# A change to a kernel

A Trainium2 kernel in Tile. Each change is traced through the code before it is run; then its result is given, and at the end why.

## The inputs

From the reference program:

~~~python
D_MODEL = 1024
BATCH = 1
SEQ = 256
DEPTH = 1
D_FF = 2816
A_HEADS = 8
A_HEAD_DIM = 64
A_WIDTH = A_HEADS * A_HEAD_DIM
MOBA_BLOCK = 256
MOBA_TOPK = 3
Q_CHUNK = 64
G_GROUPS = 8
G_CHUNK = 128
G_WIDTH = 512
G_GROUP_DIM = G_WIDTH // G_GROUPS
IN_WIDTH = 3 * A_WIDTH + 2 * G_WIDTH
N_BRANCHES = 2
EPS = 1e-6
kernel_name = "hybrid_moba_gmlp_macaron_block"
_drawn_inputs = setup_inputs
def setup_inputs(seed: int = 0) -> dict:
    key = jax.random.key(seed)
    ks = jax.random.split(key, 24)
    L, D = DEPTH, D_MODEL
    def w(k, shape, fan_in, mult=1.0):
        return jax.random.normal(k, shape, jnp.float32) * (mult * fan_in ** -0.5)
    def gain(k, shape):
        return 1.0 + 0.05 * jax.random.normal(k, shape, jnp.float32)
    def bias(k, shape, s=0.02):
        return s * jax.random.normal(k, shape, jnp.float32)
    return {
        "x": jax.random.normal(ks[0], (BATCH, SEQ, D), jnp.float32),
        "ffn1_norm": gain(ks[1], (L, D)),
        "ffn1_w_gate": w(ks[2], (L, D, D_FF), D),
        "ffn1_w_up": w(ks[3], (L, D, D_FF), D),
        "ffn1_w_down": w(ks[4], (L, D_FF, D), D_FF),
        "mix_norm": gain(ks[5], (L, D)),
        "w_in": w(ks[6], (L, D, IN_WIDTH), D),
        "gmlp_ln_g": gain(ks[7], (L, G_WIDTH)),
        "gmlp_ln_b": bias(ks[8], (L, G_WIDTH)),
        "gmlp_w_s": w(ks[9], (L, G_GROUPS, G_CHUNK, G_CHUNK), G_CHUNK, 0.5),
        "gmlp_b_s": 1.0 + bias(ks[10], (L, G_GROUPS, G_CHUNK), 0.05),
        "w_branch_attn": w(ks[11], (L, A_WIDTH, D), A_WIDTH),
        "w_branch_gmlp": w(ks[12], (L, G_WIDTH, D), G_WIDTH),
        "w_gate": w(ks[13], (L, D, N_BRANCHES * D), D),
        "b_gate": bias(ks[14], (L, N_BRANCHES * D)),
        "w_out": w(ks[15], (L, D, D), D),
        "ffn2_norm": gain(ks[16], (L, D)),
        "ffn2_w_gate": w(ks[17], (L, D, D_FF), D),
        "ffn2_w_up": w(ks[18], (L, D, D_FF), D),
        "ffn2_w_down": w(ks[19], (L, D_FF, D), D_FF),
        "final_norm": gain(ks[20], (D,)),
    }
def setup_inputs(seed=0):
    import zlib
    import numpy as np
    out = dict(_drawn_inputs(seed))
    spreads = {}
    factors = {'gmlp_ln_g': 8.0,
     'gmlp_ln_b': 34.678,
     'gmlp_b_s': 3.592,
     'b_gate': 8.0,
     'ffn2_norm': 3.061}
    for name, (base, spread) in spreads.items():
        noise = np.random.default_rng([zlib.crc32(name.encode()), seed]).standard_normal(out[name].shape)
        drawn = base * np.exp(spread * noise) if base else spread * noise
        out[name] = __import__('jax').numpy.asarray(drawn.astype(out[name].dtype))
    for name, factor in factors.items():
        out[name] = (out[name] * factor).astype(out[name].dtype)
    return out
~~~

## The kernel

This version passes the check below.

~~~python
from contextlib import ExitStack
import numpy as np
import concourse.bass as bass
import concourse.tile as tile
from concourse import mybir
from concourse._compat import with_exitstack
from concourse.masks import make_identity
F32 = mybir.dt.float32
F32R = mybir.dt.float32r
BF16 = mybir.dt.bfloat16
AF = mybir.ActivationFunctionType
ALU = mybir.AluOpType
AX = mybir.AxisListType
PSUM = bass.MemoryType.PSUM
P = 128
D = 1024
S = 256
NT = S // P
DFF = 2816
KB = D // P
FB = DFF // P
HEADS = 8
HD = 64
AW = HEADS * HD
GG = 8
GW = 512
EPS = 1e-6
UC = 256
RING = 5
RAW = 3
LOOK = 3
STAGED = 4
WARM = 14
CUTS0 = (0, 1, 2, 4, 6, 8)
CUTS1 = (0, 2, 4, 8)
@with_exitstack
def block_kernel(ctx, tc, t, out):
    nc = tc.nc
    consts = ctx.enter_context(tc.tile_pool(name="consts", bufs=1))
    rawp = ctx.enter_context(tc.tile_pool(name="rawp", bufs=RAW))
    wp = ctx.enter_context(tc.tile_pool(name="wp", bufs=RING))
    act = ctx.enter_context(tc.tile_pool(name="act", bufs=1))
    tmp = ctx.enter_context(tc.tile_pool(name="tmp", bufs=2))
    small = ctx.enter_context(tc.tile_pool(name="small", bufs=4))
    psum = ctx.enter_context(tc.tile_pool(name="psum", bufs=8, space=PSUM))
    def bank(name):
        return psum.tile([P, 512], F32, tag="ps", name=name)
    h = act.tile([P, NT, D], F32, tag="h", name="h")
    def norm_gain(ap, name):
        gb = consts.tile([P, ap.shape[-1]], F32, tag="gain", name=name)
        nc.sync.dma_start(gb, ap.to_broadcast([P, ap.shape[-1]]))
        return gb
    x0 = consts.tile([P, KB + S], F32, name="x0")
    nc.sync.dma_start(x0, t["xT"][:, :KB + S])
    ident = consts.tile([P, P], F32, name="ident")
    make_identity(nc, ident)
    nhalf = consts.tile([P, 1], F32, name="nhalf")
    nc.vector.memset(nhalf, -0.5)
    eps = consts.tile([P, 1], F32, name="eps")
    nc.vector.memset(eps, EPS)
    warm = small.tile([P, 1], F32, tag="warm", name="warm", bufs=1)
    nc.scalar.activation(warm, nhalf, AF.Silu)
    zeros = small.tile([P, S], BF16, tag="zeros", name="zeros", bufs=1)
    nc.vector.memset(zeros, 0.0)
    wps = bank("warm")
    for i in range(WARM):
        nc.tensor.matmul(wps[:, :S], zeros[:, :P], zeros, start=True, stop=True)
    units = []
    def add_units(name, n):
        first = len(units)
        units.extend((name, i) for i in range(n))
        return first
    NF = DFF // UC
    f1 = len(units)
    for u in range(NF):
        add_one = [("f1g", u), ("f1u", u)]
        units.extend(add_one)
    f1d = add_units("f1d", FB // 2)
    mv = add_units("v", 2)
    mgv = add_units("gv", 2)
    mq = add_units("qk", 4)
    mu = add_units("u", 2)
    mg = add_units("gate", 8)
    mb = len(units)
    for i in range(2):
        units.extend([("ba", i), ("bg", i)])
    mo = add_units("out", 4)
    f2 = len(units)
    for u in range(NF):
        units.extend([("f2g", u), ("f2u", u)])
    f2d = add_units("f2d", FB // 2)
    parts = {}
    loaded = [0]
    staging = [act.tile([P, FB, S], F32, tag=f"aT{p}", name=f"stage{p}") for p in "hl"]
    def stage(i, k, n):
        return staging[i // 2][:, i % 2 * KB + k:i % 2 * KB + k + n, :]
    def load_to(n, before=None):
        while loaded[0] < min(n, len(units)):
            i = loaded[0]
            loaded[0] += 1
            name, u = units[i]
            src = t[name][u]
            a, b = src.shape[1:]
            wh = wp.tile([P, a, b], F32R, tag="wh", name=f"wh{i}")
            wl = wp.tile([P, a, b], F32R, tag="wl", name=f"wl{i}")
            cuts = CUTS0 if i == 0 else CUTS1 if i == 1 else (0, a // 2, a)
            for k, end in zip(cuts, cuts[1:]):
                step = end - k
                if before:
                    before(k, step)
                raw = (stage(i, k, step) if i < STAGED else
                       rawp.tile([P, step, b], F32, tag="raw", name=f"raw{i}_{k}"))
                nc.sync.dma_start(raw, src[:, k:k + step, :])
                split(wh[:, k:k + step, :], wl[:, k:k + step, :], raw)
            parts[i] = wh, wl
    def unit(i):
        load_to(i + 1 + LOOK)
        return parts[i]
    def mm3(ps, st, mv_, first, last):
        (sh, sl), (mh, ml) = st, mv_
        nc.tensor.matmul(ps, sh, mh, start=first, stop=False)
        nc.tensor.matmul(ps, sh, ml, start=False, stop=False)
        nc.tensor.matmul(ps, sl, mh, start=False, stop=last)
    def split(hi, lo, src):
        nc.scalar.copy(hi, src)
        nc.vector.tensor_sub(lo, src, hi.bitcast(F32))
    def alloc_T(name, tags):
        return [tuple(act.tile([P, 4, S], F32R, tag=f"{tag}{p}", name=f"{name}{c}{p}") for p in "hl")
                for c, tag in enumerate(tags)]
    def block_of(nT, k):
        return nT[k // 4][0][:, k % 4, :], nT[k // 4][1][:, k % 4, :]
    def put_T(nT, src, j, half):
        ps = bank(f"tr{j}{half}")
        for b in range(4):
            nc.tensor.transpose(ps[:, b * P:(b + 1) * P], src[:, b * P:(b + 1) * P], ident)
        tk = slice(j * P, (j + 1) * P)
        split(nT[half][0][:, :, tk], nT[half][1][:, :, tk], ps.rearrange("p (b t) -> p b t", b=4))
    def gained(hh, gain, j, half):
        sl = slice(half * 512, half * 512 + 512)
        hg = tmp.tile([P, 512], F32, tag="hg", name=f"hg{j}{half}")
        nc.vector.tensor_mul(hg, hh[:, j, sl], gain[:, sl])
        return hg
    sums = {}
    def square_sum(hh, j, hf, name):
        if hf == 0:
            sums[name, j] = small.tile([P, 2], F32, tag="ss", name=f"ss{name}{j}")
        sq = tmp.tile([P, 512], BF16, tag="sq", name=f"sq{name}{j}{hf}", bufs=1)
        nc.scalar.activation(sq, hh[:, j, hf * 512:(hf + 1) * 512], AF.Square,
                             accum_out=sums[name, j][:, hf:hf + 1])
    def rstd_of(j, name):
        ss = sums.pop((name, j))
        ms = small.tile([P, 1], F32, tag="ms", name=f"ms{name}{j}")
        nc.vector.tensor_add(ms, ss[:, 0:1], ss[:, 1:2])
        nc.vector.tensor_scalar(ms, ms, 1.0 / D, EPS, op0=ALU.mult, op1=ALU.add)
        r = small.tile([P, 1], F32, tag="rstd", name=f"rstd{name}{j}")
        nc.gpsimd.tensor_tensor(r, ms, nhalf, op=ALU.pow)
        return r
    def rows_of(rs, name):
        ps = bank(f"rows{name}")
        for j in range(NT):
            nc.tensor.transpose(ps[:, j * P:(j + 1) * P], rs[j].to_broadcast([P, P]), ident)
        r = small.tile([P, S], F32, tag="rows", name=f"rowsb{name}", bufs=2)
        nc.scalar.copy(r, ps[:, :S])
        return r
    def by_weights(ps, i, nT, blk, kb=KB, k0=0, cols=None):
        wh, wl = unit(i)
        c = slice(blk * P, (blk + 1) * P)
        for k in range(kb):
            mm3(ps, (wh[:, k, c], wl[:, k, c]), block_of(nT, k0 + k), k == 0, k == kb - 1)
    def by_tokens(ps, i, nT, j):
        wh, wl = unit(i)
        tk = slice(j * P, (j + 1) * P)
        for k in range(KB):
            mm3(ps, tuple(p[:, tk] for p in block_of(nT, k)), (wh[:, k, :], wl[:, k, :]), k == 0, k == KB - 1)
    HALVES = ((0, 512), (512, 512))
    def down(i0, n_units, part_of, scale, hh, name, done, put=None, following=(), cuts=(HALVES, HALVES)):
        acc = {(j, c0): bank(f"acc{name}{j}{c0}") for j in range(NT) for c0, n in cuts[j]}
        K = 2 * n_units
        def part(i, kk, j, c0, n):
            wh, wl = unit(i0 + i)
            tk = slice(j * P, (j + 1) * P)
            k = 2 * i + kk
            c = slice(c0, c0 + n)
            mm3(acc[j, c0][:, :n], tuple(p[:, tk] for p in part_of(k)), (wh[:, kk, c], wl[:, kk, c]),
                k == 0, k == K - 1)
        for i in range(n_units - 2):
            for kk in range(2):
                for j in range(NT):
                    for c0, n in cuts[j]:
                        part(i, kk, j, c0, n)
        for j in range(NT):
            for hf, (c0, n) in enumerate(cuts[j]):
                for i in range(n_units - 2, n_units):
                    for kk in range(2):
                        part(i, kk, j, c0, n)
                sl = slice(c0, c0 + n)
                nc.vector.scalar_tensor_tensor(hh[:, j, sl], acc[j, c0][:, :n],
                                               scale, hh[:, j, sl], op0=ALU.mult, op1=ALU.add)
                done(hh, j, hf)
                if put and j == 1:
                    if hf == 0:
                        put(0, 0)
                        put(0, 1)
                    else:
                        for q in range(2):
                            put(1, q)
                            following[q]()
    def ffn_alloc(name):
        aT = (act.tile([P, FB, S], F32R, tag="aTh", name=f"{name}h"),
              act.tile([P, FB, S], F32R, tag="aTl", name=f"{name}l"))
        return aT, lambda k: (aT[0][:, k, :], aT[1][:, k, :])
    def gate_up(aT, ps, rows, name, f):
        gu = tmp.tile([P, 2, S], F32, tag="gu", name=f"gu{name}{f}")
        nc.vector.tensor_mul(gu, ps.rearrange("p (two t) -> p two t", two=2),
                             rows[:, None, :].to_broadcast([P, 2, S]))
        sg = tmp.tile([P, S], F32, tag="s", name=f"sg{name}{f}")
        nc.scalar.activation(sg, gu[:, 0, :], AF.Silu)
        a = tmp.tile([P, S], F32, tag="a", name=f"a{name}{f}")
        nc.vector.tensor_mul(a, sg, gu[:, 1, :])
        split(aT[0][:, f, :], aT[1][:, f, :], a)
    def ffn_blocks(i0, aT, nT, rows, name, fs):
        for f in fs:
            ps = bank(f"{name}gu{f}")
            by_weights(ps[:, :S], i0 + 2 * (f // 2), nT, f % 2)
            by_weights(ps[:, S:], i0 + 2 * (f // 2) + 1, nT, f % 2)
            gate_up(aT, ps, rows, name, f)
    nT = alloc_T("n1", ("nA", "nB"))
    xT = [act.tile([P, 4, S], F32, tag=f"nC{p}", name=f"xT{p}") for p in "hl"]
    def load_x(k, n):
        k0 = k % 4
        hi, lo = (p[:, k0:k0 + n, :] for p in nT[k // 4])
        if k:
            xk = xT[k // 4][:, k0:k0 + n, :]
            c = KB + k * S
            nc.sync.dma_start(xk, t["xT"][:, c:c + n * S].rearrange("p (k t) -> p k t", k=n))
        else:
            xk = x0[:, None, KB:]
        for q in range(n):
            g = x0[:, k + q:k + q + 1]
            nc.scalar.activation(hi[:, q, :], xk[:, q, :], AF.Identity, scale=g)
            nc.vector.scalar_tensor_tensor(lo[:, q, :], xk[:, q, :], g, hi[:, q, :].bitcast(F32),
                                           op0=ALU.mult, op1=ALU.subtract)
    load_to(1, load_x)
    load_to(STAGED)
    for j in range(NT):
        nc.sync.dma_start(h[:, j, :], t["x"][j * P:(j + 1) * P, :])
    aT, aT_block = ffn_alloc("f1")
    first = [bank(f"f1gu{f}") for f in range(4)]
    for i in range(4):
        wh, wl = unit(f1 + i)
        for k in range(KB):
            for b in range(2):
                c = slice(b * P, (b + 1) * P)
                mm3(first[i // 2 * 2 + b][:, i % 2 * S:(i % 2 + 1) * S], (wh[:, k, c], wl[:, k, c]),
                    block_of(nT, k), k == 0, k == KB - 1)
    rs = []
    for j in range(NT):
        for hf in range(2):
            square_sum(h, j, hf, "1")
        rs.append(rstd_of(j, "1"))
    rows = rows_of(rs, "1")
    for f, ps in enumerate(first):
        gate_up(aT, ps, rows, "f1", f)
    ffn_blocks(f1, aT, nT, rows, "f1", range(4, FB))
    gain2 = norm_gain(t["mix_norm"], "gain2")
    bgate = consts.tile([P, 2 * KB], F32, name="bgate")
    nc.sync.dma_start(bgate, t["b_gate"])
    bs = consts.tile([P, GG // 2, P], F32, name="bs")
    for two in range(2):
        nc.sync.dma_start(bs[two * HD:(two + 1) * HD],
                            t["b_s"][two:two + 1].to_broadcast([HD, GG // 2, P]))
    wsT = consts.tile([P, GG, P], F32, name="wsT")
    nc.sync.dma_start(wsT, t["w_sT"])
    nc.gpsimd.affine_select(out=wsT, in_=wsT, compare_op=ALU.is_ge, fill=0.0, base=0,
                            pattern=[[0, GG], [1, P]], channel_multiplier=-1)
    mask = consts.tile([P, P], F32, name="mask")
    nc.gpsimd.memset(mask, 0.0)
    nc.gpsimd.affine_select(out=mask, in_=mask, compare_op=ALU.is_ge, fill=-3.0e38,
                            base=0, pattern=[[-1, P]], channel_multiplier=1)
    nT2 = alloc_T("n2", ("nA", "nB"))
    rs2 = {}
    def to_norm(nT, gain, rs, name):
        hg = {}
        def done(new, j, hf):
            hg[j, hf] = gained(new, gain, j, hf)
            square_sum(new, j, hf, name)
            if hf:
                rs[j] = rstd_of(j, name)
        return done, lambda j, hf: put_T(nT, hg.pop((j, hf)), j, hf)
    pv = [None, None]
    def value(j, u):
        if u == 0:
            pv[j] = bank(f"pv{j}")
        by_tokens(pv[j][:, u * UC:(u + 1) * UC], mv + u, nT2, j)
    done, put = to_norm(nT2, gain2, rs2, "2")
    down(f1d, FB // 2, aT_block, 0.5, h, "h1", done, put,
         (lambda: value(0, 0), lambda: value(0, 1)))
    gain3 = norm_gain(t["ffn2_norm"], "gain3")
    mix_a = act.tile([P, FB, S], F32, tag="aTh", name="mix_a")
    mix_b = act.tile([P, FB, S], F32, tag="aTl", name="mix_b")
    gates = mix_a[:, :2 * KB, :]
    gv = mix_a[:, 2 * KB:2 * KB + 4, :].rearrange("p (j a) t -> p j (a t)", j=NT)
    va = mix_b[:, 0:4, :].rearrange("p (j a) t -> p j (a t)", j=NT)
    uT = mix_b[:, 4:8, :]
    lng = mix_a[:, 20:22, :].rearrange("p a t -> p (a t)")
    lnb = mix_b[:, 20:22, :].rearrange("p a t -> p (a t)")
    nc.sync.dma_start(lng, t["ln_g"].to_broadcast([P, GW]))
    nc.sync.dma_start(lnb, t["ln_b"].to_broadcast([P, GW]))
    prob = [mix_b[:, 8:12, :].rearrange("p a (b n) -> p (a b) n", b=2), mix_b[:, 12:20, :]]
    for u in range(2):
        value(1, u)
    for j in range(NT):
        nc.vector.tensor_scalar(va[:, j, :], pv[j], rs2[j], None, op0=ALU.mult)
    pgv = [bank(f"pgv{j}") for j in range(NT)]
    for u in range(2):
        for j in range(NT):
            by_tokens(pgv[j][:, u * UC:(u + 1) * UC], mgv + u, nT2, j)
    rows2 = rows_of(rs2, "2")
    for j in range(NT):
        nc.scalar.activation(gv[:, j, :], pgv[j], AF.Gelu_apprx_tanh, scale=rs2[j])
    def layer_norm(j):
        st = small.tile([P, 6], F32, tag="st", name=f"st{j}")
        nc.vector.bn_stats(st, gv[:, j, :])
        mvr = small.tile([P, 2], F32, tag="mvr", name=f"mvr{j}")
        nc.vector.bn_aggr(mvr, st)
        ve = small.tile([P, 1], F32, tag="ve", name=f"ve{j}")
        nc.vector.tensor_scalar(ve, mvr[:, 1:2], EPS, None, op0=ALU.add)
        r = small.tile([P, 1], F32, tag="lnr", name=f"lnr{j}")
        nc.gpsimd.tensor_tensor(r, ve, nhalf, op=ALU.pow)
        nc.vector.tensor_scalar(gv[:, j, :], gv[:, j, :], mvr[:, 0:1], r, op0=ALU.subtract, op1=ALU.mult)
        nc.vector.tensor_mul(gv[:, j, :], gv[:, j, :], lng)
        nc.vector.tensor_add(gv[:, j, :], gv[:, j, :], lnb)
    qT = act.tile([P, HEADS // 2, S], F32, tag="nCh", name="qT")
    kT = act.tile([P, HEADS // 2, S], F32, tag="nCl", name="kT")
    for f in range(8):
        pq = bank(f"pq{f}")
        by_weights(pq[:, :S], mq + f // 2, nT2, f % 2)
        nc.vector.tensor_mul((qT if f < 4 else kT)[:, f % 4, :], pq[:, :S], rows2)
    for j in range(NT):
        layer_norm(j)
    for f in range(4):
        pu = bank(f"pu{f}")
        by_weights(pu[:, :S], mu + f // 2, nT2, f % 2)
        us = tmp.tile([P, S], F32, tag="us", name=f"uz{f}")
        nc.vector.tensor_mul(us, pu[:, :S], rows2)
        nc.scalar.activation(uT[:, f, :], us, AF.Gelu_apprx_tanh)
    for j in range(NT):
        n = (j + 1) * P
        per = 512 // n
        pr = prob[j]
        pr2 = pr.rearrange("p (a two) n -> p a two n", two=2)
        for a0 in range(0, HEADS // 2, per):
            pair = [bank(f"sc{j}{a0}{two}") for two in range(2)]
            for a in range(per):
                for two in range(2):
                    r = slice(two * HD, (two + 1) * HD)
                    nc.tensor.matmul(pair[two][:, a * n:(a + 1) * n], qT[r, a0 + a, j * P:(j + 1) * P],
                                     kT[r, a0 + a, :n], start=True, stop=True)
            for two in range(2):
                ps = pair[two].rearrange("p (a n) -> p a n", a=per)
                to = pr2[:, a0:a0 + per, two, :]
                if j:
                    nc.scalar.copy(to[:, :, :n - P], ps[:, :, :n - P])
                nc.vector.tensor_add(to[:, :, n - P:], ps[:, :, n - P:],
                                     mask[:, None, :].to_broadcast([P, per, P]))
        mx = small.tile([P, HEADS], F32, tag="mx", name=f"mx{j}")
        nc.vector.tensor_reduce(mx, pr, axis=AX.X, op=ALU.max)
        nm = small.tile([P, HEADS], F32, tag="nm", name=f"nm{j}")
        nc.vector.tensor_scalar(nm, mx, -(HD ** -0.5), None, op0=ALU.mult)
        sm = small.tile([P, HEADS], F32, tag="sm", name=f"sm{j}")
        for hd in range(HEADS):
            nc.scalar.activation(pr[:, hd, :], pr[:, hd, :], AF.Exp, bias=nm[:, hd:hd + 1],
                                 scale=HD ** -0.5, accum_out=sm[:, hd:hd + 1])
        ri = small.tile([P, HEADS], F32, tag="ri", name=f"ri{j}")
        nc.vector.reciprocal(ri, sm)
        for hd in range(HEADS):
            nc.vector.tensor_scalar(pr[:, hd, :], pr[:, hd, :], ri[:, hd:hd + 1], None, op0=ALU.mult)
    def gate_block(f):
        pg = bank(f"pgate{f}")
        by_weights(pg[:, :S], mg + f // 2, nT2, f % 2)
        gz = tmp.tile([P, S], F32, tag="s", name=f"gz{f}")
        nc.vector.tensor_mul(gz, pg[:, :S], rows2)
        nc.scalar.activation(gates[:, f, :], gz, AF.Sigmoid, bias=bgate[:, f:f + 1])
    aoT, gmT = alloc_T("ag", ("nC", "nD"))
    def turn(hp):
        pk0, pk1 = bank(f"pk0{hp}"), bank(f"pk1{hp}")
        for a in range(2):
            hd = 2 * hp + a
            nc.tensor.transpose(pk0[:, a * S:a * S + P], prob[0][:, hd, :], ident)
            nc.tensor.transpose(pk0[:, a * S + P:a * S + S], prob[1][:, hd, :P], ident)
            nc.tensor.transpose(pk1[:, a * P:a * P + P], prob[1][:, hd, P:], ident)
        t0 = tmp.tile([P, 512], F32, tag="hg", name=f"pT0{hp}")
        nc.scalar.copy(t0, pk0)
        t1 = tmp.tile([P, S], F32, tag="a", name=f"pT1{hp}")
        nc.vector.tensor_copy(t1, pk1[:, :S])
        return t0, t1
    def attend(hp, t0, t1):
        po = bank(f"po{hp}")
        for a in range(2):
            hd = 2 * hp + a
            r = slice(a * HD, (a + 1) * HD)
            nc.tensor.matmul(po[r, :S], va[:, 0, hd * HD:(hd + 1) * HD], t0[:, a * S:(a + 1) * S],
                             start=True, stop=False)
            nc.tensor.matmul(po[r, P:S], va[:, 1, hd * HD:(hd + 1) * HD], t1[:, a * P:(a + 1) * P],
                             start=False, stop=True)
        split(aoT[0][:, hp, :], aoT[1][:, hp, :], po[:, :S])
    def spatial(gp):
        ps = bank(f"mix{gp}")
        for j in range(NT):
            for a in range(2):
                g = 2 * gp + a
                nc.tensor.matmul(ps[a * HD:(a + 1) * HD, j * P:(j + 1) * P],
                                 gv[:, j, g * HD:(g + 1) * HD], wsT[:, g, :], start=True, stop=True)
        m = tmp.tile([P, NT, P], F32, tag="s", name=f"mixb{gp}")
        nc.vector.tensor_add(m, ps[:, :S].rearrange("p (j i) -> p j i", j=NT),
                             bs[:, gp:gp + 1, :].to_broadcast([P, NT, P]))
        m2 = tmp.tile([P, S], F32, tag="us", name=f"gm{gp}")
        nc.vector.tensor_mul(m2, m.rearrange("p j i -> p (j i)"), uT[:, gp, :])
        split(gmT[0][:, gp, :], gmT[1][:, gp, :], m2)
    for f in range(2 * KB):
        if f >= 7 and f % 2 == 1 and f < 15:
            turned = turn((f - 7) // 2)
        gate_block(f)
        if f >= 8 and f % 2 == 0:
            attend(f // 2 - 4, *turned)
        if f % 2 == 1 and f < 8:
            spatial(f // 2)
    mT = alloc_T("mg", ("nA", "nB"))
    for f in range(KB):
        i = mb + 2 * (f // 4)
        pa, pg = bank(f"pa{f}"), bank(f"pgm{f}")
        by_weights(pa[:, :S], i, [aoT], f % 4, kb=4)
        by_weights(pg[:, :S], i + 1, [gmT], f % 4, kb=4)
        m0 = tmp.tile([P, S], F32, tag="s", name=f"m0{f}")
        nc.vector.tensor_mul(m0, pa[:, :S], gates[:, f, :])
        m1 = tmp.tile([P, S], F32, tag="us", name=f"m1{f}")
        nc.vector.tensor_mul(m1, pg[:, :S], gates[:, KB + f, :])
        m2 = tmp.tile([P, S], F32, tag="a", name=f"m2{f}")
        nc.vector.tensor_add(m2, m0, m1)
        split(*block_of(mT, f), m2)
    nT3 = alloc_T("n3", ("nC", "nD"))
    rs3 = {}
    pgu = [[None, None], [None, None]]
    def first_columns(j, i):
        pgu[j][i] = bank(f"f2{'gu'[i]}{j}")
        by_tokens(pgu[j][i][:, :UC], f2 + i, nT3, j)
    done, put = to_norm(nT3, gain3, rs3, "3")
    down(mo, 4, lambda k: block_of(mT, k), 1.0, h, "h2", done, put,
         (lambda: first_columns(0, 0), lambda: first_columns(0, 1)))
    gain4 = norm_gain(t["final_norm"], "gain4")
    aT, aT_block = ffn_alloc("f2")
    for i in range(2):
        first_columns(1, i)
    rows = rows_of(rs3, "3")
    a0 = []
    for j in range(NT):
        s = tmp.tile([P, UC], F32, tag="s", name=f"s{j}")
        nc.scalar.activation(s, pgu[j][0][:, :UC], AF.Silu, scale=rs3[j])
        a0.append(tmp.tile([P, UC], F32, tag="us", name=f"a0{j}"))
        nc.vector.scalar_tensor_tensor(a0[j], pgu[j][1][:, :UC], rs3[j], s, op0=ALU.mult, op1=ALU.mult)
    ffn_blocks(f2, aT, nT3, rows, "f2", [2])
    for j in range(NT):
        pt = bank(f"f2t{j}")
        for b in range(2):
            nc.tensor.transpose(pt[:, b * P:(b + 1) * P], a0[j][:, b * P:(b + 1) * P], ident)
        tk = slice(j * P, (j + 1) * P)
        split(aT[0][:, 0:2, tk], aT[1][:, 0:2, tk], pt[:, :UC].rearrange("p (b t) -> p b t", b=2))
    ffn_blocks(f2, aT, nT3, rows, "f2", range(3, FB))
    last_cuts = (HALVES, ((0, 512), (512, 256), (768, 256)))
    ms, o = {}, {}
    def done3(new, j, i):
        c0, n = last_cuts[j][i]
        sl = slice(c0, c0 + n)
        if i == 0:
            o[j] = act.tile([P, D], F32, tag=f"n{'CD'[j]}h", name=f"o{j}")
        ss = small.tile([P, 1], F32, tag="ss", name=f"ss4{j}{i}")
        sq = tmp.tile([P, 512], BF16, tag="sq", name=f"sq4{j}{i}", bufs=1)
        nc.scalar.activation(sq[:, :n], new[:, j, sl], AF.Square, scale=D ** -0.5, accum_out=ss)
        nc.vector.tensor_mul(o[j][:, sl], new[:, j, sl], gain4[:, sl])
        m = small.tile([P, 1], F32, tag="ms", name=f"ms4{j}{i}")
        nc.gpsimd.tensor_add(m, ss, ms[j] if i else eps)
        ms[j] = m
        if c0 + n < D:
            return
        r = small.tile([P, 1], F32, tag="rstd", name=f"rstd4{j}")
        nc.gpsimd.tensor_tensor(r, m, nhalf, op=ALU.pow)
        y, rows = o[j], slice(j * P, (j + 1) * P)
        if j == 0:
            nc.scalar.activation(y[:, :512], y[:, :512], AF.Copy, scale=r)
            nc.gpsimd.tensor_mul(y[:, 512:], y[:, 512:], r.to_broadcast([P, 512]))
        else:
            nc.vector.tensor_scalar(y[:, :256], y[:, :256], r, None, op0=ALU.mult)
            nc.scalar.activation(y[:, 256:512], y[:, 256:512], AF.Copy, scale=r)
            nc.vector.tensor_scalar(y[:, 512:], y[:, 512:], r, None, op0=ALU.mult)
        nc.sync.dma_start(out[rows, :512], y[:, :512])
        nc.sync.dma_start(out[rows, 512:], y[:, 512:])
    down(f2d, FB // 2, aT_block, 0.5, h, "h3", done3, cuts=last_cuts)
def _packed(inputs):
    def cols(w, k, c):
        kk, n = w.shape
        return w.reshape(kk // P, P, n // c, c).transpose(2, 1, 0, 3)
    def rows(w):
        kk, n = w.shape
        return w.reshape(kk // (2 * P), 2, P, n).transpose(0, 2, 1, 3)
    a = {k: np.asarray(v) for k, v in inputs.items()}
    w_in = a["w_in"][0]
    got = {
        "x": a["x"][0],
        "xT": np.concatenate([a["ffn1_norm"][0].reshape(KB, P).T,
                              a["x"][0].reshape(S, KB, P).transpose(2, 1, 0).reshape(P, -1)], 1),
        "f1g": cols(a["ffn1_w_gate"][0], D, UC), "f1u": cols(a["ffn1_w_up"][0], D, UC),
        "f1d": rows(a["ffn1_w_down"][0]),
        "f2g": cols(a["ffn2_w_gate"][0], D, UC), "f2u": cols(a["ffn2_w_up"][0], D, UC),
        "f2d": rows(a["ffn2_w_down"][0]),
        "qk": cols(w_in[:, :2 * AW], D, UC), "v": cols(w_in[:, 2 * AW:3 * AW], D, UC),
        "u": cols(w_in[:, 3 * AW:3 * AW + GW], D, UC), "gv": cols(w_in[:, 3 * AW + GW:], D, UC),
        "gate": cols(a["w_gate"][0], D, UC),
        "ba": cols(a["w_branch_attn"][0], AW, 512), "bg": cols(a["w_branch_gmlp"][0], GW, 512),
        "out": rows(a["w_out"][0]),
        "mix_norm": a["mix_norm"], "ffn2_norm": a["ffn2_norm"],
        "final_norm": a["final_norm"][None],
        "ln_g": a["gmlp_ln_g"], "ln_b": a["gmlp_ln_b"],
        "b_gate": a["b_gate"][0].reshape(2 * KB, P).T,
        "b_s": a["gmlp_b_s"][0].reshape(GG // 2, 2, P).transpose(1, 0, 2),
        "w_sT": a["gmlp_w_s"][0].transpose(2, 0, 1),
    }
    return {k: np.ascontiguousarray(v) for k, v in got.items()}
def kernel(**inputs):
    import concourse.bacc as bacc
    from concourse.bass_utils import run_bass_kernel_spmd
    nc = bacc.Bacc("TRN2", target_bir_lowering=False, num_devices=1)
    arrays, t = {}, {}
    for name, a in _packed(inputs).items():
        arrays[f"in_{name}"] = a
        t[name] = nc.dram_tensor(f"in_{name}", a.shape, mybir.dt.from_np(a.dtype), kind="ExternalInput").ap()
    out = nc.dram_tensor("out_dram", (S, D), F32, kind="ExternalOutput").ap()
    with tile.TileContext(nc) as tc:
        with tc.manual_schedule(engines={mybir.EngineType.PE, mybir.EngineType.SP}):
            block_kernel(tc, t, out)
    r = run_bass_kernel_spmd(nc, [arrays], core_ids=[0])
    return r.results[0]["out_dram"].reshape(1, S, D)
~~~

## The check

Each version is built for the chip and then run in the instruction-level simulator with its race detector on. The run must end, and the outputs must be finite and agree with the reference within bounds. A version can fail by a data race, a semaphore race, a deadlock, NaN or inf, wrong values, a read of memory that it has not written, or a refusal by the build. The simulator fills memory that was never written with NaN and refuses most reads of bytes that still belong to an earlier tile. Tile gives a tile its slot at its first write; tiles of one tag take their slots in the order in which the code first writes them, while other ready work may be reordered; a deadlock over slots is found when the kernel is built.

## Change 1, to the kernel above

~~~diff
--- before.py
+++ after.py
@@ -50,7 +50,7 @@
         gb = consts.tile([P, ap.shape[-1]], F32, tag="gain", name=name)
         nc.sync.dma_start(gb, ap.to_broadcast([P, ap.shape[-1]]))
         return gb
-    x0 = consts.tile([P, KB + S], F32, name="x0")
+    x0 = h[:, 0, :KB + S]
     nc.sync.dma_start(x0, t["xT"][:, :KB + S])
     ident = consts.tile([P, P], F32, name="ident")
     make_identity(nc, ident)
@@ -101,8 +101,7 @@
             name, u = units[i]
             src = t[name][u]
             a, b = src.shape[1:]
-            wh = wp.tile([P, a, b], F32R, tag="wh", name=f"wh{i}")
-            wl = wp.tile([P, a, b], F32R, tag="wl", name=f"wl{i}")
+            w = wp.tile([P, a, 2, b], F32R, tag="w", name=f"w{i}")
             cuts = CUTS0 if i == 0 else CUTS1 if i == 1 else (0, a // 2, a)
             for k, end in zip(cuts, cuts[1:]):
                 step = end - k
@@ -111,30 +110,46 @@
                 raw = (stage(i, k, step) if i < STAGED else
                        rawp.tile([P, step, b], F32, tag="raw", name=f"raw{i}_{k}"))
                 nc.sync.dma_start(raw, src[:, k:k + step, :])
-                split(wh[:, k:k + step, :], wl[:, k:k + step, :], raw)
-            parts[i] = wh, wl
+                split(w[:, k:k + step, 0, :], w[:, k:k + step, 1, :], raw)
+            parts[i] = w
     def unit(i):
         load_to(i + 1 + LOOK)
         return parts[i]
+    def mm_side(ps, st, both, first, last):
+        sh, sl = st
+        n = both.shape[-1]
+        m = both.rearrange("p two n -> p (two n)")
+        def low():
+            nc.tensor.matmul(ps[:, n:], sl, both[:, 0, :], start=False, stop=False)
+        if last:
+            low()
+        nc.tensor.matmul(ps, sh, m, start=first, stop=last)
+        if not last:
+            low()
     def mm3(ps, st, mv_, first, last):
         (sh, sl), (mh, ml) = st, mv_
         nc.tensor.matmul(ps, sh, mh, start=first, stop=False)
         nc.tensor.matmul(ps, sh, ml, start=False, stop=False)
         nc.tensor.matmul(ps, sl, mh, start=False, stop=last)
+    def collect(to, ps):
+        lo = tmp.tile([P, S], F32, tag="lo", name="lo")
+        nc.scalar.copy(lo, ps[:, S:])
+        nc.vector.tensor_add(to, ps[:, :S], lo)
     def split(hi, lo, src):
         nc.scalar.copy(hi, src)
         nc.vector.tensor_sub(lo, src, hi.bitcast(F32))
     def alloc_T(name, tags):
-        return [tuple(act.tile([P, 4, S], F32R, tag=f"{tag}{p}", name=f"{name}{c}{p}") for p in "hl")
-                for c, tag in enumerate(tags)]
+        return [act.tile([P, 4, 2, S], F32R, tag=tag, name=f"{name}{c}") for c, tag in enumerate(tags)]
+    def both_of(nT, k):
+        return nT[k // 4][:, k % 4]
     def block_of(nT, k):
-        return nT[k // 4][0][:, k % 4, :], nT[k // 4][1][:, k % 4, :]
+        return both_of(nT, k)[:, 0, :], both_of(nT, k)[:, 1, :]
     def put_T(nT, src, j, half):
         ps = bank(f"tr{j}{half}")
         for b in range(4):
             nc.tensor.transpose(ps[:, b * P:(b + 1) * P], src[:, b * P:(b + 1) * P], ident)
         tk = slice(j * P, (j + 1) * P)
-        split(nT[half][0][:, :, tk], nT[half][1][:, :, tk], ps.rearrange("p (b t) -> p b t", b=4))
+        split(nT[half][:, :, 0, tk], nT[half][:, :, 1, tk], ps.rearrange("p (b t) -> p b t", b=4))
     def gained(hh, gain, j, half):
         sl = slice(half * 512, half * 512 + 512)
         hg = tmp.tile([P, 512], F32, tag="hg", name=f"hg{j}{half}")
@@ -159,29 +174,31 @@
         ps = bank(f"rows{name}")
         for j in range(NT):
             nc.tensor.transpose(ps[:, j * P:(j + 1) * P], rs[j].to_broadcast([P, P]), ident)
-        r = small.tile([P, S], F32, tag="rows", name=f"rowsb{name}", bufs=2)
+        r = small.tile([P, S], F32, tag="rows", name=f"rowsb{name}", bufs=1)
         nc.scalar.copy(r, ps[:, :S])
         return r
-    def by_weights(ps, i, nT, blk, kb=KB, k0=0, cols=None):
-        wh, wl = unit(i)
+    def by_weights(name, i, nT, blk, kb=KB):
+        ps, w = bank(name), unit(i)
         c = slice(blk * P, (blk + 1) * P)
         for k in range(kb):
-            mm3(ps, (wh[:, k, c], wl[:, k, c]), block_of(nT, k0 + k), k == 0, k == kb - 1)
-    def by_tokens(ps, i, nT, j):
-        wh, wl = unit(i)
+            mm_side(ps, (w[:, k, 0, c], w[:, k, 1, c]), both_of(nT, k), k == 0, k == kb - 1)
+        return ps
+    def by_tokens(name, i, nT, j):
+        ps, w = bank(name), unit(i)
         tk = slice(j * P, (j + 1) * P)
         for k in range(KB):
-            mm3(ps, tuple(p[:, tk] for p in block_of(nT, k)), (wh[:, k, :], wl[:, k, :]), k == 0, k == KB - 1)
+            mm_side(ps, tuple(p[:, tk] for p in block_of(nT, k)), w[:, k], k == 0, k == KB - 1)
+        return ps
     HALVES = ((0, 512), (512, 512))
     def down(i0, n_units, part_of, scale, hh, name, done, put=None, following=(), cuts=(HALVES, HALVES)):
         acc = {(j, c0): bank(f"acc{name}{j}{c0}") for j in range(NT) for c0, n in cuts[j]}
         K = 2 * n_units
         def part(i, kk, j, c0, n):
-            wh, wl = unit(i0 + i)
+            w = unit(i0 + i)
             tk = slice(j * P, (j + 1) * P)
             k = 2 * i + kk
             c = slice(c0, c0 + n)
-            mm3(acc[j, c0][:, :n], tuple(p[:, tk] for p in part_of(k)), (wh[:, kk, c], wl[:, kk, c]),
+            mm3(acc[j, c0][:, :n], tuple(p[:, tk] for p in part_of(k)), (w[:, kk, 0, c], w[:, kk, 1, c]),
                 k == 0, k == K - 1)
         for i in range(n_units - 2):
             for kk in range(2):
@@ -209,10 +226,8 @@
         aT = (act.tile([P, FB, S], F32R, tag="aTh", name=f"{name}h"),
               act.tile([P, FB, S], F32R, tag="aTl", name=f"{name}l"))
         return aT, lambda k: (aT[0][:, k, :], aT[1][:, k, :])
-    def gate_up(aT, ps, rows, name, f):
-        gu = tmp.tile([P, 2, S], F32, tag="gu", name=f"gu{name}{f}")
-        nc.vector.tensor_mul(gu, ps.rearrange("p (two t) -> p two t", two=2),
-                             rows[:, None, :].to_broadcast([P, 2, S]))
+    def gate_up(aT, gu, rows, name, f):
+        nc.vector.tensor_mul(gu, gu, rows[:, None, :].to_broadcast([P, 2, S]))
         sg = tmp.tile([P, S], F32, tag="s", name=f"sg{name}{f}")
         nc.scalar.activation(sg, gu[:, 0, :], AF.Silu)
         a = tmp.tile([P, S], F32, tag="a", name=f"a{name}{f}")
@@ -220,47 +235,48 @@
         split(aT[0][:, f, :], aT[1][:, f, :], a)
     def ffn_blocks(i0, aT, nT, rows, name, fs):
         for f in fs:
-            ps = bank(f"{name}gu{f}")
-            by_weights(ps[:, :S], i0 + 2 * (f // 2), nT, f % 2)
-            by_weights(ps[:, S:], i0 + 2 * (f // 2) + 1, nT, f % 2)
-            gate_up(aT, ps, rows, name, f)
+            gu = tmp.tile([P, 2, S], F32, tag="gu", name=f"gu{name}{f}")
+            for i in range(2):
+                collect(gu[:, i, :], by_weights(f"{name}{'gu'[i]}{f}", i0 + 2 * (f // 2) + i, nT, f % 2))
+            gate_up(aT, gu, rows, name, f)
     nT = alloc_T("n1", ("nA", "nB"))
-    xT = [act.tile([P, 4, S], F32, tag=f"nC{p}", name=f"xT{p}") for p in "hl"]
+    xT = act.tile([P, KB, S], F32, tag="nC", name="xT")
     def load_x(k, n):
-        k0 = k % 4
-        hi, lo = (p[:, k0:k0 + n, :] for p in nT[k // 4])
         if k:
-            xk = xT[k // 4][:, k0:k0 + n, :]
+            xk = xT[:, k:k + n, :]
             c = KB + k * S
             nc.sync.dma_start(xk, t["xT"][:, c:c + n * S].rearrange("p (k t) -> p k t", k=n))
         else:
             xk = x0[:, None, KB:]
         for q in range(n):
             g = x0[:, k + q:k + q + 1]
-            nc.scalar.activation(hi[:, q, :], xk[:, q, :], AF.Identity, scale=g)
-            nc.vector.scalar_tensor_tensor(lo[:, q, :], xk[:, q, :], g, hi[:, q, :].bitcast(F32),
+            hi, lo = block_of(nT, k + q)
+            nc.scalar.activation(hi, xk[:, q, :], AF.Identity, scale=g)
+            nc.vector.scalar_tensor_tensor(lo, xk[:, q, :], g, hi.bitcast(F32),
                                            op0=ALU.mult, op1=ALU.subtract)
     load_to(1, load_x)
     load_to(STAGED)
     for j in range(NT):
         nc.sync.dma_start(h[:, j, :], t["x"][j * P:(j + 1) * P, :])
     aT, aT_block = ffn_alloc("f1")
-    first = [bank(f"f1gu{f}") for f in range(4)]
+    first = act.tile([P, 4, 2, S], F32, tag="nD", name="first")
     for i in range(4):
-        wh, wl = unit(f1 + i)
+        w = unit(f1 + i)
+        ps = [bank(f"f1{'gu'[i % 2]}{i // 2 * 2 + b}") for b in range(2)]
         for k in range(KB):
             for b in range(2):
                 c = slice(b * P, (b + 1) * P)
-                mm3(first[i // 2 * 2 + b][:, i % 2 * S:(i % 2 + 1) * S], (wh[:, k, c], wl[:, k, c]),
-                    block_of(nT, k), k == 0, k == KB - 1)
+                mm_side(ps[b], (w[:, k, 0, c], w[:, k, 1, c]), both_of(nT, k), k == 0, k == KB - 1)
+        for b in range(2):
+            collect(first[:, i // 2 * 2 + b, i % 2, :], ps[b])
     rs = []
     for j in range(NT):
         for hf in range(2):
             square_sum(h, j, hf, "1")
         rs.append(rstd_of(j, "1"))
     rows = rows_of(rs, "1")
-    for f, ps in enumerate(first):
-        gate_up(aT, ps, rows, "f1", f)
+    for f in range(4):
+        gate_up(aT, first[:, f], rows, "f1", f)
     ffn_blocks(f1, aT, nT, rows, "f1", range(4, FB))
     gain2 = norm_gain(t["mix_norm"], "gain2")
     bgate = consts.tile([P, 2 * KB], F32, name="bgate")
@@ -287,11 +303,9 @@
             if hf:
                 rs[j] = rstd_of(j, name)
         return done, lambda j, hf: put_T(nT, hg.pop((j, hf)), j, hf)
-    pv = [None, None]
+    pv = {}
     def value(j, u):
-        if u == 0:
-            pv[j] = bank(f"pv{j}")
-        by_tokens(pv[j][:, u * UC:(u + 1) * UC], mv + u, nT2, j)
+        pv[j, u] = by_tokens(f"pv{j}{u}", mv + u, nT2, j)
     done, put = to_norm(nT2, gain2, rs2, "2")
     down(f1d, FB // 2, aT_block, 0.5, h, "h1", done, put,
          (lambda: value(0, 0), lambda: value(0, 1)))
@@ -309,15 +323,17 @@
     prob = [mix_b[:, 8:12, :].rearrange("p a (b n) -> p (a b) n", b=2), mix_b[:, 12:20, :]]
     for u in range(2):
         value(1, u)
-    for j in range(NT):
-        nc.vector.tensor_scalar(va[:, j, :], pv[j], rs2[j], None, op0=ALU.mult)
-    pgv = [bank(f"pgv{j}") for j in range(NT)]
+    for (j, u), ps in pv.items():
+        lo = tmp.tile([P, UC], F32, tag="lo", name=f"vl{j}{u}")
+        nc.scalar.activation(lo, ps[:, UC:], AF.Copy, scale=rs2[j])
+        nc.vector.scalar_tensor_tensor(va[:, j, u * UC:(u + 1) * UC], ps[:, :UC], rs2[j], lo,
+                                       op0=ALU.mult, op1=ALU.add)
     for u in range(2):
         for j in range(NT):
-            by_tokens(pgv[j][:, u * UC:(u + 1) * UC], mgv + u, nT2, j)
+            collect(gv[:, j, u * UC:(u + 1) * UC], by_tokens(f"pgv{j}{u}", mgv + u, nT2, j))
     rows2 = rows_of(rs2, "2")
     for j in range(NT):
-        nc.scalar.activation(gv[:, j, :], pgv[j], AF.Gelu_apprx_tanh, scale=rs2[j])
+        nc.scalar.activation(gv[:, j, :], gv[:, j, :], AF.Gelu_apprx_tanh, scale=rs2[j])
     def layer_norm(j):
         st = small.tile([P, 6], F32, tag="st", name=f"st{j}")
         nc.vector.bn_stats(st, gv[:, j, :])
@@ -330,19 +346,17 @@
         nc.vector.tensor_scalar(gv[:, j, :], gv[:, j, :], mvr[:, 0:1], r, op0=ALU.subtract, op1=ALU.mult)
         nc.vector.tensor_mul(gv[:, j, :], gv[:, j, :], lng)
         nc.vector.tensor_add(gv[:, j, :], gv[:, j, :], lnb)
-    qT = act.tile([P, HEADS // 2, S], F32, tag="nCh", name="qT")
-    kT = act.tile([P, HEADS // 2, S], F32, tag="nCl", name="kT")
+    qk = act.tile([P, 2 * (HEADS // 2), S], F32, tag="nC", name="qk")
+    qT, kT = qk[:, :4], qk[:, 4:]
     for f in range(8):
-        pq = bank(f"pq{f}")
-        by_weights(pq[:, :S], mq + f // 2, nT2, f % 2)
-        nc.vector.tensor_mul((qT if f < 4 else kT)[:, f % 4, :], pq[:, :S], rows2)
+        collect(qk[:, f, :], by_weights(f"pq{f}", mq + f // 2, nT2, f % 2))
+        nc.vector.tensor_mul(qk[:, f, :], qk[:, f, :], rows2)
     for j in range(NT):
         layer_norm(j)
     for f in range(4):
-        pu = bank(f"pu{f}")
-        by_weights(pu[:, :S], mu + f // 2, nT2, f % 2)
         us = tmp.tile([P, S], F32, tag="us", name=f"uz{f}")
-        nc.vector.tensor_mul(us, pu[:, :S], rows2)
+        collect(us, by_weights(f"pu{f}", mu + f // 2, nT2, f % 2))
+        nc.vector.tensor_mul(us, us, rows2)
         nc.scalar.activation(uT[:, f, :], us, AF.Gelu_apprx_tanh)
     for j in range(NT):
         n = (j + 1) * P
@@ -376,10 +390,9 @@
         for hd in range(HEADS):
             nc.vector.tensor_scalar(pr[:, hd, :], pr[:, hd, :], ri[:, hd:hd + 1], None, op0=ALU.mult)
     def gate_block(f):
-        pg = bank(f"pgate{f}")
-        by_weights(pg[:, :S], mg + f // 2, nT2, f % 2)
         gz = tmp.tile([P, S], F32, tag="s", name=f"gz{f}")
-        nc.vector.tensor_mul(gz, pg[:, :S], rows2)
+        collect(gz, by_weights(f"pgate{f}", mg + f // 2, nT2, f % 2))
+        nc.vector.tensor_mul(gz, gz, rows2)
         nc.scalar.activation(gates[:, f, :], gz, AF.Sigmoid, bias=bgate[:, f:f + 1])
     aoT, gmT = alloc_T("ag", ("nC", "nD"))
     def turn(hp):
@@ -403,7 +416,7 @@
                              start=True, stop=False)
             nc.tensor.matmul(po[r, P:S], va[:, 1, hd * HD:(hd + 1) * HD], t1[:, a * P:(a + 1) * P],
                              start=False, stop=True)
-        split(aoT[0][:, hp, :], aoT[1][:, hp, :], po[:, :S])
+        split(aoT[:, hp, 0, :], aoT[:, hp, 1, :], po[:, :S])
     def spatial(gp):
         ps = bank(f"mix{gp}")
         for j in range(NT):
@@ -416,7 +429,7 @@
                              bs[:, gp:gp + 1, :].to_broadcast([P, NT, P]))
         m2 = tmp.tile([P, S], F32, tag="us", name=f"gm{gp}")
         nc.vector.tensor_mul(m2, m.rearrange("p j i -> p (j i)"), uT[:, gp, :])
-        split(gmT[0][:, gp, :], gmT[1][:, gp, :], m2)
+        split(gmT[:, gp, 0, :], gmT[:, gp, 1, :], m2)
     for f in range(2 * KB):
         if f >= 7 and f % 2 == 1 and f < 15:
             turned = turn((f - 7) // 2)
@@ -428,22 +441,22 @@
     mT = alloc_T("mg", ("nA", "nB"))
     for f in range(KB):
         i = mb + 2 * (f // 4)
-        pa, pg = bank(f"pa{f}"), bank(f"pgm{f}")
-        by_weights(pa[:, :S], i, [aoT], f % 4, kb=4)
-        by_weights(pg[:, :S], i + 1, [gmT], f % 4, kb=4)
         m0 = tmp.tile([P, S], F32, tag="s", name=f"m0{f}")
-        nc.vector.tensor_mul(m0, pa[:, :S], gates[:, f, :])
         m1 = tmp.tile([P, S], F32, tag="us", name=f"m1{f}")
-        nc.vector.tensor_mul(m1, pg[:, :S], gates[:, KB + f, :])
+        collect(m0, by_weights(f"pa{f}", i, [aoT], f % 4, kb=4))
+        nc.vector.tensor_mul(m0, m0, gates[:, f, :])
+        collect(m1, by_weights(f"pgm{f}", i + 1, [gmT], f % 4, kb=4))
+        nc.vector.tensor_mul(m1, m1, gates[:, KB + f, :])
         m2 = tmp.tile([P, S], F32, tag="a", name=f"m2{f}")
         nc.vector.tensor_add(m2, m0, m1)
         split(*block_of(mT, f), m2)
     nT3 = alloc_T("n3", ("nC", "nD"))
     rs3 = {}
-    pgu = [[None, None], [None, None]]
+    gu0 = {}
     def first_columns(j, i):
-        pgu[j][i] = bank(f"f2{'gu'[i]}{j}")
-        by_tokens(pgu[j][i][:, :UC], f2 + i, nT3, j)
+        if i == 0:
+            gu0[j] = tmp.tile([P, 2, UC], F32, tag="gu", name=f"f2gu0{j}")
+        collect(gu0[j][:, i, :], by_tokens(f"f2{'gu'[i]}{j}", f2 + i, nT3, j))
     done, put = to_norm(nT3, gain3, rs3, "3")
     down(mo, 4, lambda k: block_of(mT, k), 1.0, h, "h2", done, put,
          (lambda: first_columns(0, 0), lambda: first_columns(0, 1)))
@@ -455,9 +468,9 @@
     a0 = []
     for j in range(NT):
         s = tmp.tile([P, UC], F32, tag="s", name=f"s{j}")
-        nc.scalar.activation(s, pgu[j][0][:, :UC], AF.Silu, scale=rs3[j])
+        nc.scalar.activation(s, gu0[j][:, 0, :], AF.Silu, scale=rs3[j])
         a0.append(tmp.tile([P, UC], F32, tag="us", name=f"a0{j}"))
-        nc.vector.scalar_tensor_tensor(a0[j], pgu[j][1][:, :UC], rs3[j], s, op0=ALU.mult, op1=ALU.mult)
+        nc.vector.scalar_tensor_tensor(a0[j], gu0[j][:, 1, :], rs3[j], s, op0=ALU.mult, op1=ALU.mult)
     ffn_blocks(f2, aT, nT3, rows, "f2", [2])
     for j in range(NT):
         pt = bank(f"f2t{j}")
@@ -472,7 +485,7 @@
         c0, n = last_cuts[j][i]
         sl = slice(c0, c0 + n)
         if i == 0:
-            o[j] = act.tile([P, D], F32, tag=f"n{'CD'[j]}h", name=f"o{j}")
+            o[j] = act.tile([P, 2 * D], F32, tag=f"n{'CD'[j]}", name=f"o{j}")
         ss = small.tile([P, 1], F32, tag="ss", name=f"ss4{j}{i}")
         sq = tmp.tile([P, 512], BF16, tag="sq", name=f"sq4{j}{i}", bufs=1)
         nc.scalar.activation(sq[:, :n], new[:, j, sl], AF.Square, scale=D ** -0.5, accum_out=ss)
@@ -484,7 +497,7 @@
             return
         r = small.tile([P, 1], F32, tag="rstd", name=f"rstd4{j}")
         nc.gpsimd.tensor_tensor(r, m, nhalf, op=ALU.pow)
-        y, rows = o[j], slice(j * P, (j + 1) * P)
+        y, rows = o[j][:, :D], slice(j * P, (j + 1) * P)
         if j == 0:
             nc.scalar.activation(y[:, :512], y[:, :512], AF.Copy, scale=r)
             nc.gpsimd.tensor_mul(y[:, 512:], y[:, 512:], r.to_broadcast([P, 512]))
~~~

### Trace

1. The diff, hunk by hunk.
   - `x0` becomes `h[:, 0, :KB + S]` instead of its own consts tile.
   - `wh`/`wl` become one ring tile `w` `[P, a, 2, b]`, tag "w".
   - `mm_side` and `collect` are new, with tmp tag "lo".
   - `alloc_T` gives tiles `[P, 4, 2, S]`, tags nA to nD. `both_of`, `block_of` and `put_T` follow.
   - "rows" goes to `bufs=1`.
   - `by_weights`/`by_tokens` take their own bank and return it; `down` indexes `w`.
   - `gate_up` works in place on SBUF `gu`. `xT` is one nC tile, and `first` is an SBUF tile in nD.
   - `pv` becomes four banks. `gv`, `qk`, `us`, `gz`, `m0`, `m1` and `gu0` are filled by `collect`.
   - `o[j]` is `[P, 2 * D]`, with `y` its first half.

2. Does the `x` load overwrite `x0` while its gains are still needed? `h` is created above `x0`. The first write is `nc.sync.dma_start(x0, ...)`. Readers are `xk = x0[:, None, KB:]` (k=0) and `g = x0[:, k + q:k + q + 1]` for k+q = 0..7. `CUTS0` calls `load_x` at (0,1), (1,1), (2,2), (4,2), (6,2), all inside `load_to(1, load_x)`, traced before `dma_start(h[:, j, :], ...)`. Both uses lie in one tile, so the overwrite depends on those ACT and DVE readers. SP stalls there, but the readers need only `x0` and `xT` DMAs issued earlier on SP, so no cycle forms. `square_sum` reads `h` after the reload.

3. Does `mm_side` compute the three products once each? n = 256 and `m` is `[P, 512]`, contiguous because `two` and n are the inner dims. At k=0, the full matmul with start=True writes columns 0..255 with sh·mh and 256..511 with sh·ml, then `low` adds sl·mh into 256..511. At k=3 the order is the same with no start. At k=7, `low` goes first onto already written columns, then the full matmul adds with stop=True. With kb=4 the last k is 3, again distinct from the first. The Trainium skill's PSUM page says a start clears the written bits of the whole bank; here one group owns the whole bank, so no sibling group is lost. The output is 512 fp32, exactly one bank. The sum of the halves is the former result.

4. Can ACT and DVE collide in `collect`? `nc.scalar.copy(lo, ps[:, S:])` and `tensor_add(to, ps[:, :S], lo)` read the same bank, and the PSUM page warns that even two reads collide. The add takes `lo`, written by the copy, so it waits for the copy's completion. The `va` pair is chained through `lo` likewise. Each DVE op has one PSUM input.

5. Shapes at the callers. `by_tokens` passes `w[:, k]` = `[P, 2, 256]` for v, gv, f2g, f2u, all with b = UC = 256. `ba`/`bg` have b = 512, but are used only as stationary slices of 128 columns, f%4 = 0..3. `down` uses `w[:, kk, 0, c]` with b = 1024 and still calls `mm3`. `split(w[:, k:k + step, 0, :], ...)` has shape `[P, step, b]`, matching `raw`; the bitcast keeps element size. `put_T` gives `[P, 4, 128]` against the rearranged bank. These agree.

6. Space, in bytes per partition. Each old `wh`, `wl` was 8 KiB; `w` is 16 KiB, five slots either way: 81920. The n tags are 4 × 8192 against 8 × 4096. `xT`, `qk`, `first` and `o` are each 8192, fitting. New: "lo", 2 × 1024 = 2048. Removed: `x0`, 264 × 4 = 1056, and one rows slot, 1024. Net −32, so the total does not grow.

7. Slots of reused tags. nC: `xT`, `qk`, `aoT`, n3[0], `o0`. nD: `first`, `gmT`, n3[1], `o1`. `qk` is last read by the scores, traced before `attend` writes `aoT`. `first` is last read in `gate_up`, well before `spatial`. n3 ends with ffn2, before `done3`. With one "rows" slot, rows 1 ends with ffn1, rows 2 with `gate_block(15)`, before rows 3 is written. `xT` row 0 is never written, but k=0 reads `x0` instead.

8. Could tmp slots lock? "gu" has two. `gu0[0]` and `gu0[1]` hold both until `a0`, which needs only rs3. f=2's `collect` is traced afterwards and waits for them; nothing in `a0` waits on f=2. `a0` holds both "us" slots during `ffn_blocks [2]`, which uses gu, lo, s, a, but no us. "lo" lives from one copy to one add. The `vl` tiles wait for rs2, made from `h` without later PE work. `m0` is "s", `m1` "us", `m2` "a".

9. PSUM slots: eight. In the first loop two banks per unit are written, total eight, each emptied by `collect` with no dependence on `rows`. After `down` h1, four `pv` banks wait on rs2, beside tr banks that empty by `split`; pgv banks come after and empty at once. h2's following banks are now collected early. h3 uses five accumulators. The order of first writes is program order on PE.

10. The weight ring: unit i loads up to i+3, which takes the slot of i−2. `value(0,1)` loads through mv+4, the slot of mv−1, finished; `value(1,0)` still finds mv. The pgv call on mv+2 loads mv+5 over mv after its last use is traced. One tile per unit in place of two changes no count.

11. Uninitialised reads: `gv` halves u=0,1 are both collected before the Gelu; `first[:, f]` gets g and u from units 0..3 before `gate_up`; `o[j]` beyond D is never read. The repeated name "lo" is a label; the slots follow the tag.

12. Weighing: no step leaves a fault. The riskiest new access is the reload of `h[:, 0]` over `x0`, closed by all `load_x` readers being traced earlier on the same tile; next is the shared bank in `collect`, closed by the `lo` chain. A pass is forecast, with residual doubt on builder details.

Verdict before the run: it passes the check (chance of passing: 88 in 100).

### Result

The version passed the check.

## Why change 1 passed

A near version was refused by the build:

~~~text
ValueError: Not enough space for pool "small" with 3.90625 kb per partition, max_allocated=0 in MemoryType.SB. There was 2.6875 kb per partition left
  Pool allocated at kernel.py:44
  line 552, in kernel: block_kernel(tc, t, out)
~~~

From that version to this one:

~~~diff
--- before.py
+++ after.py
@@ -51,5 +51,5 @@
         nc.sync.dma_start(gb, ap.to_broadcast([P, ap.shape[-1]]))
         return gb
-    x0 = consts.tile([P, KB + S], F32, name="x0")
+    x0 = h[:, 0, :KB + S]
     nc.sync.dma_start(x0, t["xT"][:, :KB + S])
     ident = consts.tile([P, P], F32, name="ident")
@@ -175,5 +175,5 @@
         for j in range(NT):
             nc.tensor.transpose(ps[:, j * P:(j + 1) * P], rs[j].to_broadcast([P, P]), ident)
-        r = small.tile([P, S], F32, tag="rows", name=f"rowsb{name}", bufs=2)
+        r = small.tile([P, S], F32, tag="rows", name=f"rowsb{name}", bufs=1)
         nc.scalar.copy(r, ps[:, :S])
         return r
~~~

The change adds the tag "lo": two slots of `[P, S]` fp32, 2 × 1024 = 2048 bytes per partition. The two lines of the near diff pay for it.

The message gives the budget. Pool "small" wanted 3.90625 KiB, 4000 bytes: eleven tags of four padded 32-byte slots are 1408, `warm` 32, `zeros` 512, two "rows" slots 2048. Left were 2.6875 KiB, 2752 bytes. The deciding rule, from the message, is that a pool must fit in what remains.

`bufs=1` on "rows" lowers the need to 2976. Taking `x0` from `h[:, 0, :KB + S]` frees 264 × 4 = 1056, so 3808 remain and 832 are spare. Either line alone fails by this count (4000 against 3808, or 2976 against 2752); neither single edit was run.

Both savings must also be safe to share. Every read of `x0` is inside `load_to(1, load_x)`, traced before `nc.sync.dma_start(h[:, j, :], ...)` rewrites the same tile, so Tile orders that load behind them. The readers need only earlier loads. With one "rows" slot, rows "1" is last read in the first FFN, rows "2" in the gates, before rows "3" is written.

On a chip. No chip run of this version is shown, and a pass in the simulator leaves that open.

The trace in hindsight. The forecast was right. Step 6 decided the space question: 2048 added against 1056 + 1024 = 2080 removed, net −32, measured from a kernel that fits. The message agrees: the starting kernel had 800 bytes spare, this one 832. Steps 2 and 7 closed the sharing that those savings bring. Step 4 rests on the add reading `lo`, which orders the two reads of one bank. The result settles step 12's doubt about builder details, for the build and the simulator only.

To carry over. When a change adds a rotating SBUF tag to a nearly full kernel, add its slots in bytes against every slot removed, then check that each buffer shared to make room has its last read traced before the rewrite.
